# A change to a kernel

A Trainium2 kernel in raw Bass. Each change is traced through the code before it is run; then its result is given, and at the end why.

## The inputs

From the reference program:

~~~python
D_MODEL = 1024
BATCH = 1
SEQ = 512
DEPTH = 2
N_MIXERS = 2
N_A = (DEPTH + 1) // 2
N_B = DEPTH // 2
HG_EXPAND = 128
HG_HEADS = D_MODEL // 128
HG_FDIM = HG_HEADS * HG_EXPAND
HG_VDIM = D_MODEL // HG_HEADS
HG_CHUNK = 64
FOX_HEAD_DIM = 64
FOX_HEADS = D_MODEL // FOX_HEAD_DIM
FOX_BLOCK = 128
D_FF = 4 * D_MODEL
N_MOD = 6
EPS = 1e-6
kernel_name = "hybrid_hgrn2_fox_adaln_block"
_drawn_inputs = setup_inputs
def setup_inputs(seed: int = 0) -> dict:
    key = jax.random.key(seed)
    ks = jax.random.split(key, 20)
    D, F = D_MODEL, HG_FDIM
    nrm = jax.random.normal
    return {
        "x": nrm(ks[0], (BATCH, SEQ, D), jnp.float32),
        "c": nrm(ks[1], (BATCH, D), jnp.float32),
        "w_mod": nrm(ks[2], (DEPTH, D, N_MOD * D), jnp.float32) * (0.5 * D ** -0.5),
        "b_mod": nrm(ks[3], (DEPTH, N_MOD * D), jnp.float32) * 0.02,
        "norm1_w": 1.0 + 0.05 * nrm(ks[4], (DEPTH, D), jnp.float32),
        "norm2_w": 1.0 + 0.05 * nrm(ks[5], (DEPTH, D), jnp.float32),
        "hg_w_in": nrm(ks[6], (N_A, D, 2 * F + 2 * D), jnp.float32) * D ** -0.5,
        "hg_w_out": nrm(ks[7], (N_A, D, D), jnp.float32) * D ** -0.5,
        "hg_lb": 0.5 * nrm(ks[8], (DEPTH + 1, F), jnp.float32),
        "hg_gn_w": 1.0 + 0.05 * nrm(ks[9], (N_A, HG_VDIM), jnp.float32),
        "fox_w_in": nrm(ks[10], (N_B, D, 4 * D + FOX_HEADS), jnp.float32) * D ** -0.5,
        "fox_b_f": jax.random.uniform(ks[11], (N_B, FOX_HEADS), jnp.float32, 1.0, 4.0),
        "fox_qn_w": 1.0 + 0.05 * nrm(ks[12], (N_B, FOX_HEAD_DIM), jnp.float32),
        "fox_kn_w": 1.0 + 0.05 * nrm(ks[13], (N_B, FOX_HEAD_DIM), jnp.float32),
        "fox_w_out": nrm(ks[14], (N_B, D, D), jnp.float32) * D ** -0.5,
        "mlp_w1": nrm(ks[15], (DEPTH, D, D_FF), jnp.float32) * D ** -0.5,
        "mlp_w2": nrm(ks[16], (DEPTH, D_FF, D), jnp.float32) * D_FF ** -0.5,
        "final_w": 1.0 + 0.05 * nrm(ks[17], (D,), jnp.float32),
    }
def setup_inputs(seed=0):
    import zlib
    import numpy as np
    out = dict(_drawn_inputs(seed))
    spreads = {}
    factors = {'norm1_w': 3.949,
     'hg_lb': 8.0,
     'hg_gn_w': 4.854,
     'fox_qn_w': 21.494,
     'fox_kn_w': 8.0,
     'norm2_w': 4.5}
    for name, (base, spread) in spreads.items():
        noise = np.random.default_rng([zlib.crc32(name.encode()), seed]).standard_normal(out[name].shape)
        drawn = base * np.exp(spread * noise) if base else spread * noise
        out[name] = __import__('jax').numpy.asarray(drawn.astype(out[name].dtype))
    for name, factor in factors.items():
        out[name] = (out[name] * factor).astype(out[name].dtype)
    return out
~~~

## The kernel

This version passes the check below. Parts that the changes do not touch are left out, as marked.

~~~python
import numpy as np
import concourse.bass as bass
import concourse.mybir as mybir
from concourse.alu_op_type import AluOpType as ALU
from contextlib import ExitStack
F32 = mybir.dt.float32
F32R = mybir.dt.float32r
BF16 = mybir.dt.bfloat16
U8 = mybir.dt.uint8
ACT = mybir.ActivationFunctionType
AX = mybir.AxisListType
P = 128
T = 512
TT = T // P
D = 1024
KT = D // P
EPS = 1e-6
HEADS = 16
DH = 64
GROUPS = 4
GH = 2
FH = 4
GW = D // GROUPS
FF = 4 * D
HALF = FF // 2 // P
Q_IN, Q_OUT, Q_MLP = 0, 8, 10
LAYER_QUADS = 26
# ... lines 28 to 33 left out
def build(nc, x_t, c_row, stream, mod_rows, w_forget, params, out_t):
    keep = ExitStack()
    with keep:
        def sem(name):
            return keep.enter_context(nc.semaphore(name))
        def sb(name, shape, dt, ctx=keep):
# ... lines 40 to 47 left out
        small = sb("small", [P, 64], F32)
        dots = sb("dots", [P, 4], F32)
        qkw = sb("qkw", [P, 1], F32)
        ident = sb("ident", [P, P], F32)
# ... lines 52 to 57 left out
        den = sb("den", [P, 64], F32)
        meand = sb("meand", [P, 2], F32)
        scr = [sb(f"scr{i}", [P, T], F32) for i in range(2)]
        sqb = sb("sqb", [P, T], F32)
        acc = sb("acc", [P, T], F32)
# ... lines 63 to 76 left out
        y0 = [sb(n, [P, KT, T], F32R, hg) for n in ("y0hi", "y0lo")]
# ... lines 78 to 82 left out
        wfs = [sb(n, [P, D], F32R, mlp0) for n in ("wfhi", "wflo")]
# ... lines 84 to 86 left out
        qkt = [sb(n, [P, TT, GW], F32, fox) for n in ("qt", "kt")]
        qkT = [sb(n, [P, 4, T], F32, fox) for n in ("qT", "kT")]
        vt = sb("vt", [P, TT, 2 * GW], F32, fox)
        gs = sb("gs", [P, 2, T], F32, fox)
        ot = sb("ot", [P, TT, GW], F32, fox)
        prob = sb("prob", [P, 2, T], F32, fox)
        pT = sb("pT", [P, 2, T], F32, fox)
        fb = sb("fb", [P, 2 * FH, T], F32, fox)
        h2 = [sb(n, [P, KT, T], F32R, fox) for n in ("h2hi", "h2lo")]
        y1 = [sb(n, [P, KT, T], F32R, fox) for n in ("y1hi", "y1lo")]
# ... lines 97 to 102 left out
        ps = [keep.enter_context(nc.psum_tensor(f"bank{i}", [P, T], F32)) for i in range(8)]
        raw_in = [sem(f"raw_in{i}") for i in range(4)]
        w_hi, w_lo = sem("w_hi"), sem("w_lo")
        pe_blk = sem("pe_blk")
# ... lines 107 to 118 left out
        x_sq, x_upd = sem("x_sq"), sem("x_upd")
        x_acc = sem("x_acc")
        n_sum, n_var, n_rst, n_dg, n_bc = (sem(n) for n in ("n_sum", "n_var", "n_rst", "n_dg", "n_bc"))
        h_t, h_hi, h_lo = (sem(n) for n in ("h_t", "h_hi", "h_lo"))
        ev_q, ev_f, ev_v, ev_g = (sem(n) for n in ("ev_q", "ev_f", "ev_v", "ev_g"))
# ... lines 124 to 128 left out
        y_t, y_hi, y_lo = (sem(n) for n in ("y_t", "y_hi", "y_lo"))
        ff_r, ff_sq, ff_hi, ff_lo = (sem(n) for n in ("ff_r", "ff_sq", "ff_hi", "ff_lo"))
        f_w, f_wl, f_pe, f_ln, f_out, f_dram = (
            sem(n) for n in ("f_w", "f_wl", "f_pe", "f_ln", "f_out", "f_dram"))
        f_bc = [sem(f"f_bc{i}") for i in range(2)]
        fx_q, fx_v, fx_g = (sem(n) for n in ("fx_q", "fx_v", "fx_g"))
        fss = sem("fss")
        f_var, f_rst, f_nrm, f_tr, f_te = (sem(n) for n in ("f_var", "f_rst", "f_nrm", "f_tr", "f_te"))
        s_pe, s_ns, s_p, s_tr, s_pt, s_pv, s_rd, s_o = (
            sem(n) for n in ("s_pe", "s_ns", "s_p", "s_tr", "s_pt", "s_pv", "s_rd", "s_o"))
        ot_tr = sem("ot_tr")
        fy_t, fy_hi, fy_lo = (sem(n) for n in ("fy_t", "fy_hi", "fy_lo"))
        out_t_ready, out_done = sem("out_t_ready"), sem("out_done")
        NORM_SQ = [1, 2, 4, 5, 7]
        UPD = [0, KT, 3 * KT, 4 * KT]
        NORM_BANKS = [ps[2:4]] + [ps[6:8]] * 4
        DG = [sqb, acc]
        UNITS = FH * TT
        full = [[i] for i in range(10)] + [[10, 11], [12, 13], [14, 15]]
        HALVES = [full] * (GROUPS - 1) + [[[0], [1], [2], [3]] + [[]] * 9]
# ... lines 149 to 155 stand in the diff
        def col(t, i):
            return t[:, bass.ds(i, 1)]
# ... lines 158 to 164 stand in the diff
            sp.dma_start(par[:, :], params).then_inc(par_in, 16)
            sp.dma_start(cb[:, :], c_row.partition_broadcast(P)).then_inc(c_in, 16)
            sp.dma_start(x[:, :, :], x_t).then_inc(x_in, 16)
            def first_rows(k):
                rows = mod_rows[0:2 * KT].rearrange("(h m) p k -> p h m k", h=2)
                sp.dma_start(modf[:, :, :].rearrange("p (h m) k -> p h m k", h=2)[:, :, k, :],
                             rows[:, :, k, :]).then_inc(modf_in[k], 16)
            def weight(quad, j):
                sp.dma_start(raw[:, j, :], stream[bass.ds(quad * 4 + j, 1)].rearrange("b p n -> (b p) n")
# ... lines 174 to 191 left out
            def both(first, end, ahead):
                with sp.Fori(first, end) as q:
# ... lines 194 to 197 left out
            def alone(first, end):
                with sp.Fori(first, end) as q:
# ... lines 200 to 213 left out
        def _(act):
            def hi_ahead(quad, j):
                act.wait_ge(pe_blk, quad * 4 + j + 1)
                act.wait_ge(raw_in[j], quad * 16 + 32)
                S.activation(whi[:, j, :], raw[:, j, :], ACT.Copy).then_inc(w_hi, 1)
            def norm(n, h, shift, first=False):
                for k in range(KT):
                    act.wait_ge(h_t, n * KT + k + 1)
                    S.activation(h[0][:, k, :], scr[k % 2][:, :], ACT.Identity,
                                 bias=mod[:, shift + k:shift + k + 1]).then_inc(h_hi, 1)
            act.wait_ge(c_in, 16)
            S.activation(cb[:, :], cb[:, :], ACT.Silu).then_inc(cact, 1)
            act.wait_ge(lb_mx, 1)
            S.activation(lbc[:, 24:48], lbc[:, 0:24], ACT.Exp).then_inc(lb_ex, 1)
            act.wait_ge(x_in, 16)
            for k in range(KT):
                if k:
                    act.wait_ge(x_acc, k)
                S.activation(sqb[:, :], x[:, k, :], ACT.Square).then_inc(x_sq, 1)
            for j in range(4):
                act.wait_ge(raw_in[j], 16)
                S.activation(whi[:, j, :], raw[:, j, :], ACT.Copy).then_inc(w_hi, 1)
            norm(0, h0, SH1)
            def hg_dense(s, b):
# ... lines 238 to 240 left out
                act.wait_ge(pe_blk, n + 1)
                if b < 2:
                    S.activation(hgate[:, j, :], ps[6 + j][:, :], ACT.Silu).then_inc(ev_g, 1)
                elif b < 4:
                    if g >= 2:
                        act.wait_ge(y_t, 2 * (g - 2) + 2)
                    S.activation(hq[:, at, :], ps[4 + j][:, :], ACT.Silu).then_inc(ev_q, 1)
                elif b < 6:
                    S.activation(hf[:, at, :], ps[6 + j][:, :], ACT.Sigmoid)
                    S.activation(hk[:, at, :], ps[6 + j][:, :], ACT.Sigmoid, scale=-1.0).then_inc(ev_f, 1)
                elif b == 7:
                    for i in range(2):
                        S.activation(hv[:, 2 * i:2 * i + 2, GW * (g % 2):GW * (g % 2) + GW],
                                     ps[4 + i][:, :].rearrange("p (t v) -> p t v", v=GW), ACT.Copy).then_inc(ev_v, 1)
                hi_ahead(n // 4, n % 4)
            def hg_core(s, slot):
                p0 = 2 * (s % 2)
                if slot == 9:
                    for j in range(GH):
                        act.wait_ge(lvl, 20 * s + 18 + 2)
                        S.activation(hf[:, p0 + j, :], ps[j][:, :], ACT.Copy)
                        S.activation(hk[:, p0 + j, 256:512], ps[2][:, 256 * j:256 * j + 256], ACT.Copy).then_inc(off, 1)
                elif slot == 10:
                    for j in range(GH):
                        act.wait_ge(o_pe, 2 * s + j + 1)
                        S.activation(hk[:, p0 + j, :], ps[3 - j][:, :], ACT.Square)
                        S.activation(hq[:, p0 + j, :], ps[3 - j][:, :], ACT.Copy).then_inc(o_ev, 1)
                elif slot == 12:
                    for j in range(GH):
                        act.wait_ge(y_t, 2 * s + j + 1)
                        S.activation(y0[0][:, 2 * s + j, :], scr[j][:, :], ACT.Copy).then_inc(y_hi, 1)
            for b in range(2, 8):
                hg_dense(-1, b)
            for s in range(GROUPS):
                for slot, ends in enumerate(ENDS[s]):
                    hg_core(s, slot)
                    for b in ends:
                        hg_dense(s, b)
            def residual(quads, q0, per, sq0, first):
                def body(q, last):
                    for j in range(4):
                        if not last:
                            hi_ahead(q0 + q, j)
                        if j % per == per - 1:
                            n = q * (4 // per) + j // per
                            act.wait_ge(x_upd, sq0 + n + 1)
                            act.wait_ge(x_acc, sq0 + n + KT)
                            S.activation(sqb[:, :], tile(x, n), ACT.Square).then_inc(x_sq, 1)
                n_loop = quads - (1 if first else 0)
                with act.Fori(0, n_loop) as q:
                    body(q, False)
                if first:
                    body(quads - 1, True)
            def mlp(layer, a, n_norm, h, sq0):
                base = layer * LAYER_QUADS + Q_MLP
                for half in range(2):
                    with act.Fori(0, 4) as q:
                        for j in range(4):
                            act.wait_ge(pe_blk, (q + base + 8 * half) * 4 + j + 1)
# ... lines 300 to 302 left out
                            S.activation(scr[j % 2][:, :], ps[j][:, :], ACT.Relu).then_inc(ff_r, 1)
                            hi_ahead(q + base + 8 * half, j)
                            act.wait_ge(ff_sq, ff_n + 1)
                            S.activation(tile(a[0], q * 4 + j), scr[j % 2][:, :], ACT.Copy).then_inc(ff_hi, 1)
                    residual(4, base + 8 * half + 4, 2, sq0 + KT * half, layer == 1 and half == 1)
            residual(2, Q_OUT, 1, 0, False)
# ... lines 309 to 311 left out
            S.activation(wfs[0][:, :], wf[:, :], ACT.Copy).then_inc(f_w, 1)
            norm(2, h2, 48 + SH1)
            act.wait_ge(f_pe, 1)
            S.activation(sqb[:, :], ps[0][:, :], ACT.Abs, bias=par[:, C_BF:C_BF + 1]).then_inc(ac, 1)
            act.wait_ge(ac, 1)
            S.activation(sqb[:, :], sqb[:, :], ACT.Exp, scale=-1.0).then_inc(ac, 1)
            act.wait_ge(ac, 2)
# ... lines 319 to 325 stand in the diff
                              fscr[FH * g:FH * g + FH, :].partition_broadcast(P)).then_inc(f_bc[g % 2], 16)
            def fox_dense(s, b):
                n = 4 * L + 6 + 8 * s + b
                g = s + 1
                act.wait_ge(pe_blk, n + 1)
                if b < 2:
                    S.activation(gs[:, b, :], ps[6 + b][:, :], ACT.Sigmoid).then_inc(fx_g, 1)
                elif b in (3, 5):
# ... lines 334 to 343 stand in the diff
                elif b == 7:
                    for i in range(2):
# ... lines 346 to 385 stand in the diff
            mlp(1, a1, 3, h3, 4 * KT)
        @block.gpsimd
        def _(pool):
            G.memset(ident[:, :], 0.0).then_inc(gp, 1)
            G.memset(mhalf[:, :], -0.5).then_inc(gp, 1)
            G.memset(ones[:, :], 1.0)
# ... lines 392 to 394 left out
            G.affine_select(out=ident[:, :], in_=ident[:, :], compare_op=ALU.not_equal, fill=1.0,
                            base=0, pattern=[[-1, P]], channel_multiplier=1).then_inc(gp, 1)
            pool.wait_ge(gp, 3)
            G.tensor_copy(identb[:, :], ident[:, :]).then_inc(gp, 1)
# ... lines 399 to 405 left out
            for lv in range(MASKED):
                pool.wait_ge(gp, n)
                if lv:
                    m = 1 << (lv - 1)
                    nb = P // (2 * m)
                    v = scr[1][:, 0:P].rearrange("p (b h m) -> p b h m", h=2, m=m)
# ... lines 412 to 420 left out
                    G.tensor_copy(masks[:, lv, :], scr[1][:, 0:P]).then_inc(gp, 1)
                    n += 4
            pool.wait_ge(gp, n)
            G.memset(scr[1][:, 0:1], 0.0).then_inc(masked, 1)
# ... lines 425 to 427 left out
            def root(ready, ready_at, n, done, at=0):
                pool.wait_ge(ready, ready_at)
                G.tensor_tensor(rst[:, at:at + n], ssq[:, at:at + n], mhalf[:, 0:n], ALU.pow).then_inc(done, 1)
            root(n_var, 1, TT, n_rst)
# ... lines 432 to 437 left out
            for s in range(GROUPS):
                p0 = 2 * (s % 2)
                for slot, ends in enumerate(ENDS[s]):
                    if 1 <= slot < SPLITS - 1:
                        m = 1 << (slot - 1)
                        shape = [P, T // (2 * m), m]
                        for j in range(GH):
                            kv = hk[:, p0 + j, :].rearrange("p (b h m) -> p b h m", h=2, m=m)
                            tv = hf[:, p0 + j, :].rearrange("p (b h m) -> p b h m", h=2, m=m)
                            pool.wait_ge(lvl, 20 * s + 2 * slot + j + 1)
# ... lines 448 to 450 left out
                            if not last:
                                pool.wait_ge(kread, 14 * s + 2 * (slot - 1) + j + 1)
                                pool.wait_ge(qup, 18 * s + 2 * slot + j + 1)
# ... lines 454 to 467 left out
            L = LAYER_QUADS
# ... lines 469 to 483 left out
        def _(pe):
            def split(quad, j):
                pe.wait_ge(w_hi, quad * 4 + j + 1)
                pe.wait_ge(w_lo, quad * 4 + j + 1)
            def product(out, w, k, hh, first, last):
                wh, wl = whi[:, w, P * k:P * k + P], wlo[:, w, P * k:P * k + P]
                PE.matmul(out, wh, hh[0], start=first, stop=False)
                PE.matmul(out, wh, hh[1], start=False, stop=False)
                return PE.matmul(out, wl, hh[0], start=False, stop=last)
            def feature_block(quad, j, bank, h, k0=0, first=True, last=True):
                split(quad, j)
                for k in range(KT):
                    mm = product(ps[bank][:, :], j, k, [h[0][:, k0 + k, :], h[1][:, k0 + k, :]],
                                 first and k == 0, last and k == KT - 1)
                mm.then_inc(pe_blk, 1)
            def norm(n):
                sums, spread = NORM_BANKS[n]
                pe.wait_ge(x_acc, KT * NORM_SQ[n])
                for t in range(TT):
                    mm = PE.matmul(sums[:, t:t + 1], cols(acc, t), meand[:, 0:1], start=True, stop=True)
                mm.then_inc(n_sum, 1)
                pe.wait_ge(n_dg, n + 1)
                for t in range(TT):
                    mm = PE.matmul(cols(spread, t), ones[:, :], cols(sqb, t), start=True, stop=True)
                mm.then_inc(n_bc, 1)
            pe.wait_ge(consts, 1)
            norm(0)
            def half_feature(n, half, bank, h):
                if half == 0:
                    split(n // 4, n % 4)
                for k in range(4 * half, 4 * half + 4):
                    mm = product(ps[bank][:, :], n % 4, k, [h[0][:, k, :], h[1][:, k, :]], k == 0, k == KT - 1)
                if half:
                    mm.then_inc(pe_blk, 1)
            def quarter_token(n, quarter, bank, h):
# ... lines 519 to 521 left out
                for k in (2 * quarter, 2 * quarter + 1):
                    w0 = slice(GW * (k % 4), GW * (k % 4) + GW)
                    for t in range(TT):
# ... lines 525 to 528 left out
                        mm = PE.matmul(o, hh, wlo[:, j, w0], start=False, stop=k == KT - 1, skip_group_check=True)
                if quarter % 2:
                    mm.then_inc(pe_blk, 1)
            def hg_half(s, i):
                b, half = i // 2, i % 2
                n, g, j = 6 + 8 * s + b, s + 1, b % 2
                if half == 0:
                    if b < 2:
                        pe.wait_ge(ev_f, 2 * s + j + 1)
                    elif b < 4 and g:
                        pe.wait_ge(ev_v, 2 * (g - 1) + 2)
                    elif b in (4, 5) and g:
                        pe.wait_ge(ev_g, 2 * s + j + 1)
# ... lines 542 to 547 left out
            def together(jobs, h, ready):
                for k in range(KT):
                    pe.wait_ge(h_lo, ready + k + 1)
                    for quad, j, bank in jobs:
                        if k == 0:
                            split(quad, j)
                        mm = product(ps[bank][:, :], j, k, [h[0][:, k, :], h[1][:, k, :]], k == 0, k == KT - 1)
                        if k == KT - 1:
                            mm.then_inc(pe_blk, 1)
# ... lines 557 to 559 left out
            def hg_core(s, slot):
                p0 = 2 * (s % 2)
                for j in range(GH):
                    kk, qq = hk[:, p0 + j, :], hq[:, p0 + j, :]
                    if slot < SPLITS:
                        lv = slot
# ... lines 566 to 575 left out
                        if lv < MASKED:
                            for t in range(TT):
                                mm = PE.matmul(cols(ps[j], t), cols(kk, t), cols(qq, t), start=True, stop=True)
                        elif lv == 8:
                            PE.matmul(cols(ps[j], 0), cols(kk, 0), cols(qq, 1), start=True, stop=True)
                            mm = PE.matmul(cols(ps[j], 3), cols(kk, 2), cols(qq, 3), start=True, stop=True)
                        else:
                            PE.matmul(ps[j][:, 128:384], cols(kk, 0), qq[:, 256:512], start=True, stop=True)
                            mm = PE.matmul(ps[2][:, 256 * j:256 * j + 256], cols(kk, 1), qq[:, 256:512],
                                           start=True, stop=True)
                        mm.then_inc(lvl, 1)
                    elif slot == 10:
                        pe.wait_ge(off, 2 * s + GH)
                        if j == 0:
                            pe.wait_ge(ev_v, 2 * s + 2)
                        o, at = ps[3 - j], p0 + j
                        v = [hv[:, t, P * at:P * at + P] for t in range(TT)]
                        f_, k_ = hf[:, at, :], hk[:, at, :]
                        parts = [(0, P, v[0], cols(adiag[:, j, :], 0)), (P, T, v[0], f_[:, 0:384]),
                                 (256, T, v[1], k_[:, 256:512]), (384, T, v[2], f_[:, 384:512])]
                        parts += [(P * t, P * t + P, v[t], cols(adiag[:, j, :], t)) for t in range(1, TT)]
                        for i, (a, b, lhs, rhs) in enumerate(parts):
                            mm = PE.matmul(o[:, a:b], lhs, rhs, start=i == 0, stop=i == len(parts) - 1,
                                           skip_group_check=True)
                        mm.then_inc(o_pe, 1)
                    elif slot == 11:
                        pe.wait_ge(o_ev, 2 * s + j + 1)
                        for t in range(TT):
                            mm = PE.matmul(ps[0][:, 4 * j + t:4 * j + t + 1], cols(kk, t), meand[:, 1:2],
                                           start=True, stop=True)
                        if j == GH - 1:
                            mm.then_inc(g_sum, 1)
                    else:
                        pe.wait_ge(g_dg, 2 * s + j + 1)
# ... lines 610 to 627 stand in the diff
                    first = 0
                    if half == 0:
                        if layer:
                            pe.wait_ge(ff_r, 32 * layer)
                        together([(base, j, j) for j in range(2)], h, KT * n)
                        for j in range(2, 4):
                            feature_block(base, j, j, h)
                        first = 1
                    with pe.Fori(first, 4) as q:
                        for j in range(4):
                            pe.wait_ge(ff_r, q * 4 + (32 * layer + 16 * half + j - 3))
                            feature_block(q + base + 8 * half, j, j, h)
                    with pe.Fori(0, 4) as q:
                        for j in range(4):
                            if j % 2 == 0:
                                pe.wait_ge(x_upd, q * 2 + (UPD[2 * layer + 1] + KT * half + j // 2 - 1))
                            if j < 2:
# ... lines 645 to 664 stand in the diff
                if half == 0:
                    if b < 2:
                        pe.wait_ge(fx_q, 4 * s + 4)
                    elif b == 2 and g:
                        pe.wait_ge(fx_v, 2 * g)
                    elif b == 4 and g:
                        pe.wait_ge(fx_g, 2 * g)
                    elif b == 6:
                        pe.wait_ge(fx_q, 4 * g + 2)
                if b < 2:
# ... lines 675 to 694 stand in the diff
                          start=True, stop=False, skip_group_check=True)
                PE.matmul(o[:, n - P:n], identb[:, :], causal[:, :],
                          start=False, stop=True, skip_group_check=True).then_inc(s_pe, 1)
            def transposes(s, u):
# ... lines 699 to 705 stand in the diff
            def values(s, u):
                a, i = divmod(u, TT)
                pe.wait_ge(s_pt, UNITS * s + u + 1)
                if i == 0:
                    pe.wait_ge(s_o, FH * s + a)
                    pe.wait_ge(fy_t, 2 * s)
                v0 = GW * (s % 2) + DH * a
                for t in range(i + 1):
                    mm = PE.matmul(ps[2][:, DH * i:DH * i + DH], cols(pT[:, u % 2, :], t),
                                   vt[:, t, v0:v0 + DH], start=t == 0, stop=t == i)
                mm.then_inc(s_pv, 1)
            def turn_o(s):
                pe.wait_ge(s_o, FH * s + FH)
                for f in range(2):
# ... lines 720 to 731 stand in the diff
                    if u + 1 < UNITS:
                        scores(s, u + 1)
# ... lines 734 to 751 stand in the diff
        @block.vector
        def _(dve):
            chain = [0]
            def link(ins):
                chain[0] += 1
                ins.then_inc(dv, 1)
# ... lines 758 to 760 left out
            def diagonals(dst, roots):
                return V.tensor_tensor(dst.rearrange("p (t q) -> p t q", q=P),
                                       ident[:, :].unsqueeze(1).broadcast_to([P, TT, P]),
                                       roots.unsqueeze(2).broadcast_to([P, TT, P]), ALU.mult)
            def root_of_x(n):
                dve.wait_ge(n_sum, n + 1)
                eps_var(NORM_BANKS[n][0][:, 0:TT], TT).then_inc(n_var, 1)
                dve.wait_ge(n_rst, n + 1)
                diagonals(sqb[:, :], rst[:, 0:TT]).then_inc(n_dg, 1)
                dve.wait_ge(n_bc, n + 1)
            def t_of(n, k, gain0):
                if n * KT + k >= 2:
                    dve.wait_ge(h_lo, n * KT + k - 1)
                V.scalar_tensor_tensor(out=scr[k % 2][:, :], in0=x[:, k, :], scalar=gain[:, gain0 + k:gain0 + k + 1],
                                       in1=NORM_BANKS[n][1][:, :], op0=ALU.mult, op1=ALU.mult).then_inc(h_t, 1)
            def lower(n, k, h, shift):
                dve.wait_ge(h_hi, n * KT + k + 1)
                V.scalar_tensor_tensor(out=h[1][:, k, :], in0=scr[k % 2][:, :],
                                       scalar=mod[:, shift + k:shift + k + 1],
                                       in1=h[0][:, k, :].bitcast(F32), op0=ALU.add,
                                       op1=ALU.subtract).then_inc(h_lo, 1)
# ... lines 782 to 788 left out
            def modulation(mq, j):
# ... lines 790 to 793 left out
                V.tensor_tensor_reduce(out=mring[:, s, :], in0=mring[:, s, :], in1=cb[:, :], scale=1.0, scalar=0.0,
                                       op0=ALU.mult, op1=ALU.add, accum_out=dots[:, j:j + 1]).then_inc(mod_used, 1)
# ... lines 796 to 809 left out
            link(V.tensor_tensor(small[:, 0:8], lb[0], lb[1], ALU.max))
# ... lines 811 to 833 left out
            for k in range(KT):
# ... lines 835 to 837 left out
                V.tensor_tensor(acc[:, :], acc[:, :], sqb[:, :], ALU.add).then_inc(x_acc, 1)
# ... lines 839 to 859 left out
            def hg_core(s, slot):
                p0 = 2 * (s % 2)
                lv, m = slot, 1 << max(slot - 1, 0)
                for j in range(GH):
                    q, f = hq[:, p0 + j, :], hf[:, p0 + j, :]
                    if slot < SPLITS - 1:
                        dve.wait_ge(lvl, 20 * s + 2 * lv + j + 1)
                        bank = ps[j][:, :].rearrange("p (t q) -> p t q", q=P)
                        ad = adiag[:, j, :].rearrange("p (t q) -> p t q", q=P)
                        if lv == 0:
                            V.tensor_tensor(q, q, f, ALU.mult).then_inc(qup, 1)
                            V.tensor_tensor(ad, bank, ident[:, :].unsqueeze(1).broadcast_to([P, TT, P]),
# ... lines 872 to 877 left out
                        if lv < MASKED:
                            V.copy_predicated(ad, masks[:, lv, :].unsqueeze(1).broadcast_to([P, TT, P]),
                                              bank).then_inc(sel, 1)
                    elif slot == 10:
                        dve.wait_ge(o_ev, 2 * s + j + 1)
                        dve.wait_ge(ev_g, 2 * s + j + 1)
                        V.tensor_tensor(hgate[:, j, :], hgate[:, j, :], q, ALU.mult).then_inc(hgo, 1)
                if slot == 11:
# ... lines 886 to 890 left out
                elif slot == 12:
                    for j in range(GH):
                        dve.wait_ge(g_bc, 2 * s + j + 1)
                        dve.wait_ge(hgo, 2 * s + j + 1)
                        if s:
                            dve.wait_ge(y_lo, 2 * s + j - 1)
                        V.scalar_tensor_tensor(out=scr[j][:, :], in0=hgate[:, j, :], scalar=par[:, C_GN:C_GN + 1],
                                               in1=ps[1 + 2 * j][:, :], op0=ALU.mult, op1=ALU.mult).then_inc(y_t, 1)
                    for j in range(GH):
                        half_y(2 * s + j, scr[j], y_hi, y_lo, y0)
            for b in range(2, 8):
                hg_dense(-1, b)
            for s in range(GROUPS):
                for slot, ends in enumerate(ENDS[s]):
                    hg_core(s, slot)
                    for b in ends:
                        hg_dense(s, b)
            def residual(quads, q0, per, gate, upd0, start_at):
                link(V.memset(acc[:, :], 0.0))
                def add(n, base):
                    dve.wait_ge(x_sq, n + (base + 1))
                    dve.wait_ge(x_acc, n + base)
                    V.tensor_tensor(acc[:, :], acc[:, :], sqb[:, :], ALU.add).then_inc(x_acc, 1)
# ... lines 914 to 920 stand in the diff
                        if per == 2 and start_at is not None:
                            for s in range(2):
                                modulation(q + start_at, j + s)
                        add(n, upd0 + KT)
            def mlp(layer, a, gate, upd0):
                base = layer * LAYER_QUADS + Q_MLP
                for half in range(2):
                    with dve.Fori(0, 4) as q:
                        for j in range(4):
                            n = q * 4 + (32 * layer + 16 * half + j)
                            dve.wait_ge(ff_r, n + 1)
                            V.tensor_tensor(scr[j % 2][:, :], scr[j % 2][:, :], scr[j % 2][:, :], ALU.mult).then_inc(ff_sq, 1)
# ... lines 933 to 935 left out
                            V.tensor_tensor(tile(a[1], q * 4 + j), scr[j % 2][:, :], tile(a[0], q * 4 + j).bitcast(F32),
                                            ALU.subtract).then_inc(ff_lo, 1)
                    residual(4, base + 8 * half + 4, 2, gate, upd0 + KT * half,
# ... lines 939 to 942 left out
            residual(2, Q_OUT, 1, G1, 0, None)
# ... lines 944 to 950 left out
            V.tensor_tensor(wfs[1][:, :], wf[:, :], wfs[0][:, :].bitcast(F32), ALU.subtract).then_inc(f_wl, 1)
            norm(2, h2, 2 * KT, 48 + SH1)
            dve.wait_ge(f_pe, 1)
            link(V.memset(acc[:, :], 1.0))
            dve.wait_ge(ac, 1)
            link(V.tensor_scalar(scr[0][:, :], ps[0][:, :], par[:, C_BF:C_BF + 1], 0.0, ALU.add, ALU.min))
            dve.wait_ge(f_ln, 1)
            link(V.tensor_tensor(scr[1][:, :], sqb[:, :], scr[0][:, :], ALU.subtract))
            V.tensor_tensor_scan(out=acc[:, :], data0=acc[:, :], data1=scr[1][:, :], initial=0.0,
                                 op0=ALU.mult, op1=ALU.add).then_inc(f_out, 1)
            def sums(g, w):
# ... lines 962 to 968 stand in the diff
                                ALU.mult, ALU.add).then_inc(f_var, 1)
            def normed(g, w):
                dve.wait_ge(f_rst, 2 * g + w + 1)
                for i in range(2):
                    v = qkt[w][:, 2 * i:2 * i + 2, :].rearrange("p t (a d) -> p (t a) d", d=DH)
                    V.tensor_tensor(v, v, rst[:, 16 * w + 8 * i:16 * w + 8 * i + 8].unsqueeze(2).broadcast_to([P, 8, DH]),
                                    ALU.mult).then_inc(f_nrm, 1)
            def scored(c):
                dve.wait_ge(s_pe, c + 1)
                if c >= 2:
                    dve.wait_ge(s_p, c - 1)
            def biased(s, u):
                a, i = divmod(u, TT)
                n, c = P * (i + 1), UNITS * s + u
                V.tensor_tensor_reduce(out=scr[u % 2][:, 0:n], in0=ps[bank_of(s, u, 0)][:, 0:n],
                                       in1=fb[:, FH * (s % 2) + a, 0:n], scale=-1.0, scalar=3e38,
                                       op0=ALU.add, op1=ALU.min, accum_out=small[:, c:c + 1]).then_inc(s_ns, 1)
            def turned(s, u):
                n, c = P * (u % TT + 1), UNITS * s + u
                dve.wait_ge(s_tr, c + 1)
                if c >= 2:
                    dve.wait_ge(s_pv, c - 1)
                V.tensor_copy(pT[:, u % 2, 0:n], ps[bank_of(s, u, 1)][:, 0:n]).then_inc(s_pt, 1)
            def head_out(s, a):
                c = UNITS * s + TT * a
                dve.wait_ge(s_pv, c + TT)
                V.reciprocal(rst[:, 32 + 4 * a:36 + 4 * a], den[:, c:c + TT]).then_inc(s_rd, 1)
# ... lines 996 to 998 left out
                V.tensor_tensor(ot[:, :, DH * a:DH * a + DH],
                                ps[2][:, 0:TT * DH].rearrange("p (t d) -> p t d", d=DH),
                                rst[:, 32 + 4 * a:36 + 4 * a].unsqueeze(2).broadcast_to([P, TT, DH]),
                                ALU.mult).then_inc(s_o, 1)
            def gated(s):
                for f in range(2):
                    dve.wait_ge(ot_tr, 2 * s + f + 1)
                    dve.wait_ge(fx_g, 2 * s + 2)
                    V.tensor_tensor((acc, sqb)[f][:, :], ps[2 + f][:, :], gs[:, f, :], ALU.mult).then_inc(fy_t, 1)
            def y_lower(s):
                for f in range(2):
                    half_y(2 * s + f, (acc, sqb)[f], fy_hi, fy_lo, y1)
# ... lines 1011 to 1013 left out
            for s in range(GROUPS):
                dve.wait_ge(f_bc[s % 2], 16 * (s // 2 + 1))
                scored(UNITS * s)
                V.memset(dots[:, 0:1], 0.0)
                biased(s, 0)
                for u in range(UNITS):
                    if u + 1 < UNITS:
                        scored(UNITS * s + u + 1)
                    turned(s, u)
                    if u + 1 < UNITS:
                        biased(s, u + 1)
                    if s and u == 0:
                        gated(s - 1)
                    if s and u == 1:
                        y_lower(s - 1)
                    if u % TT == 1 and u > TT:
# ... lines 1030 to 1038 stand in the diff
            y_lower(GROUPS - 1)
            dve.wait_ge(fy_lo, KT)
            residual(2, LAYER_QUADS + Q_OUT, 1, 48 + G1, 3 * KT, None)
            norm(3, h3, 3 * KT, 48 + SH2)
            mlp(1, a1, 48 + G2, 4 * KT)
            root_of_x(4)
            for k in range(KT):
# ... lines 1046 to 1048 left out
def _laid_out(i):
    def feature_block(w, n):
        return w[:, P * n:P * n + P].reshape(KT, P, P).transpose(1, 0, 2).reshape(P, D)
# ... lines 1052 to 1056 left out
    for layer in range(2):
        def gate_blocks(g):
            w = (hg_in, fox_in)[layer]
            return [feature_block(w, 24 + 2 * g + j) for j in range(2)]
        for g in range(GROUPS):
            if g:
                blocks += gate_blocks(g - 1)
            if layer == 0:
                for part in (0, 1):
                    blocks += [feature_block(hg_in, 8 * part + 2 * g + j) for j in range(2)]
# ... lines 1067 to 1070 left out
        blocks += gate_blocks(GROUPS - 1)
        w_out = i["hg_w_out" if layer == 0 else "fox_w_out"][0]
        blocks += [feature_block(w_out, n) for n in range(KT)]
        w1, w2 = i["mlp_w1"][layer], i["mlp_w2"][layer]
        for half in range(2):
            blocks += [feature_block(w1, HALF * half + n) for n in range(HALF)]
            for n in range(KT):
                for s in range(2):
                    k0 = D * (2 * half + s)
                    blocks.append(feature_block(w2[k0:k0 + D], n))
# ... lines 1081 to 1086 left out
    bias = np.zeros((P, 1), np.float32)
    bias[0:HEADS, 0] = i["fox_b_f"][0]
    twice = [np.concatenate([i[n][0], i[n][0]])[:, None] for n in ("fox_qn_w", "fox_kn_w")]
    params = np.concatenate(
        [columns(i["norm1_w"].reshape(-1)), columns(i["norm2_w"].reshape(-1)), columns(i["final_w"]),
         columns(i["hg_lb"].reshape(-1)), i["hg_gn_w"][0][:, None], *twice, bias,
         columns(i["b_mod"].reshape(-1))], axis=1)
    x_t = np.ascontiguousarray(i["x"][0].T).reshape(KT, P, T).transpose(1, 0, 2)
    return {"x_t": x_t, "c_row": i["c"], "stream": stream, "mod_rows": mod_rows,
            "w_forget": feature_block(gate, 0), "params": params}
# ... lines 1097 to 1110 left out
~~~

## The check

Each version is built for the chip and then run in the instruction-level simulator with its race detector on. The run must end, and the outputs must be finite and agree with the reference within bounds. A version can fail by a data race, a semaphore race, a deadlock, NaN or inf, wrong values, a read of memory that it has not written, or a refusal by the build. The simulator fills memory that was never written with NaN and refuses most reads of bytes that still belong to an earlier tile. The race detector takes semaphore waits and drains, with what follows from them, as order. Queue order serves between TensorE's matmuls and transposes, except in the row-tile case below; on another engine it does not order a compute instruction's write after an earlier compute instruction's read, whatever the distance. It also counts as data races, when nothing orders them, two engines on one PSUM bank and 32-partition quadrant, reads included; two matmuls from different row tiles of one tiling mode into one bank and quadrant; and two Pool instructions in which different Q7 cores both read or both write the same 16 partitions, the cores being counted from each operand's start partition. A wait on an engine's compute instruction covers its earlier compute instructions. Most reads of SBUF or PSUM bytes last written under another tensor's name are refused, padding included.

## Change 1, to the kernel above

~~~diff
--- before.py
+++ after.py
@@ -149,7 +149,11 @@
         ENDS = [[[i // 2 for i in slot if i % 2] for slot in step] for step in HALVES]
         FHALVES = [[[u] for u in range(UNITS)]] * (GROUPS - 1) + [[[0], [1], [2], [3]] + [[]] * (UNITS - 4)]
         FENDS = [[[i // 2 for i in slot if i % 2] for slot in step] for step in FHALVES]
-        TURN_Q = 12
+        TURNS = {12: (0, 0), 13: (0, 1), 15: (1, 0)}
+        TURN_LAST = 2
+        EARLY = KT - KT // GROUPS
+        HPIECES = [0, 0, 0, 0, 2, 2, 2, 2, 2, 2, 4, 4, 4]
+        FPIECES = [0, 0, 0, 0] + [1, 1, 1, 1, 1, 1, 1, 1, 1, 2, 2, 2]
         V, S, G, PE = nc.vector, nc.scalar, nc.gpsimd, nc.tensor
         def tile(t, i):
             return t[:, bass.ds(i, 1), :].rearrange("p o n -> p (o n)")
@@ -158,7 +162,7 @@
         def cols(t, i):
             return t[:, P * i:P * (i + 1)]
         def bank_of(s, u, what):
-            return what + (4 if s == GROUPS - 1 and u % 2 and what < 2 else 0)
+            return 3 if s == GROUPS - 1 and what == 0 and u % 2 and u > 2 else what
         block = keep.enter_context(nc.Block())
         @block.sync
         def _(sp):
@@ -319,7 +323,6 @@
             S.activation(sqb[:, :], sqb[:, :], ACT.Ln, bias=1.0).then_inc(f_ln, 1)
             act.wait_ge(f_out, 1)
             act.dma_start(fscr, acc[0:HEADS, :]).then_inc(f_dram, 16)
-            act.wait_ge(f_dram, 16)
             L = LAYER_QUADS
             def forget(g):
                 act.dma_start(fb[:, FH * (g % 2):FH * (g % 2) + FH, :],
@@ -334,10 +337,11 @@
                     w = (b - 3) // 2
                     for i in range(2):
                         c = 4 * g + 2 * w + i
-                        act.wait_ge(fss, c)
+                        if c > 1:
+                            act.wait_ge(fss, c - 1)
                         if g:
                             act.wait_ge(f_tr, 4 * (g - 1) + 2 * w + 2)
-                        S.activation(sqb[:, :], ps[4 + 2 * w + i][:, :], ACT.Square)
+                        S.activation((sqb, acc)[i][:, :], ps[4 + 2 * w + i][:, :], ACT.Square)
                         S.activation(qkt[w][:, 2 * i:2 * i + 2, :],
                                      ps[4 + 2 * w + i][:, :].rearrange("p (t v) -> p t v", v=GW),
                                      ACT.Copy).then_inc(fx_q, 1)
@@ -346,40 +350,43 @@
                         S.activation(vt[:, 2 * i:2 * i + 2, GW * (g % 2):GW * (g % 2) + GW],
                                      ps[4 + i][:, :].rearrange("p (t v) -> p t v", v=GW), ACT.Copy).then_inc(fx_v, 1)
                 hi_ahead(n // 4, n % 4)
-            def turned_out(g, w):
+            def turned_out(g, w, f):
                 scale = (qkw[:, 0:1], par[:, C_KN:C_KN + 1])[w]
-                for f in range(2):
-                    act.wait_ge(f_tr, 4 * g + 2 * w + f + 1)
-                    S.activation(qkT[w][:, 2 * (g % 2) + f, :], ps[3][:, :], ACT.Copy, scale=scale).then_inc(f_te, 1)
+                act.wait_ge(f_tr, 4 * g + 2 * w + f + 1)
+                S.activation(qkT[w][:, 2 * (g % 2) + f, :], ps[3][:, :], ACT.Copy, scale=scale).then_inc(f_te, 1)
             def y_upper(s):
                 for f in range(2):
                     act.wait_ge(fy_t, 2 * s + f + 1)
                     S.activation(y1[0][:, 2 * s + f, :], (acc, sqb)[f][:, :], ACT.Copy).then_inc(fy_hi, 1)
+            fox_dense(-1, 2)
+            act.wait_ge(f_dram, 16)
             forget(0)
-            for b in range(2, 8):
+            for b in range(3, 8):
                 fox_dense(-1, b)
-            turned_out(0, 0)
-            turned_out(0, 1)
+                if b in (5, 6):
+                    turned_out(0, 0, b - 5)
+            turned_out(0, 1, 0)
             for s in range(GROUPS):
                 if s + 1 < GROUPS:
                     if s >= 1:
                         act.wait_ge(s_ns, UNITS * s)
                     forget(s + 1)
-                for u in range(UNITS):
+                for u in range(UNITS + 1):
                     n, c = P * (u % TT + 1), UNITS * s + u
-                    act.wait_ge(s_ns, c + 1)
-                    if c >= 2:
-                        act.wait_ge(s_tr, c - 1)
-                    S.activation(prob[:, u % 2, 0:n], scr[u % 2][:, 0:n], ACT.Exp, scale=-1.0,
-                                 bias=small[:, c:c + 1], accum_out=den[:, c:c + 1]).then_inc(s_p, 1)
+                    if u < UNITS:
+                        act.wait_ge(s_ns, c + 1)
+                        if c >= 2:
+                            act.wait_ge(s_tr, c - 1)
+                        S.activation(prob[:, u % 2, 0:n], scr[u % 2][:, 0:n], ACT.Exp, scale=-1.0,
+                                     bias=small[:, c:c + 1], accum_out=den[:, c:c + 1]).then_inc(s_p, 1)
                     if s and u == 1:
                         y_upper(s - 1)
-                    if s + 1 < GROUPS and u == TURN_Q + 1:
-                        turned_out(s + 1, 0)
-                    for b in FENDS[s][u]:
+                    if u == TURN_LAST + 1:
+                        turned_out(s, 1, 1)
+                    for b in FENDS[s][u - 1] if u else []:
                         fox_dense(s, b)
-                if s + 1 < GROUPS:
-                    turned_out(s + 1, 1)
+                    if s + 1 < GROUPS and u - 1 in TURNS:
+                        turned_out(s + 1, *TURNS[u - 1])
             y_upper(GROUPS - 1)
             residual(2, L + Q_OUT, 1, 3 * KT, False)
             norm(3, h3, 48 + SH2)
@@ -610,18 +617,34 @@
                         for t in range(TT):
                             mm = PE.matmul(cols(ps[1 + 2 * j], t), ones[:, :], cols(DG[j], t), start=True, stop=True)
                         mm.then_inc(g_bc, 1)
+            def w_out_begin(quad, y, first, end):
+                for i in range(first, end):
+                    j, k = divmod(i, EARLY)
+                    if k == 0:
+                        split(quad, j)
+                    product(ps[4 + j][:, :], j, k, [y[0][:, k, :], y[1][:, k, :]], k == 0, False)
+            def w_out(quad, y, y_done, upd0):
+                pe.wait_ge(*y_done)
+                for j in range(4):
+                    for k in range(EARLY, KT):
+                        mm = product(ps[4 + j][:, :], j, k, [y[0][:, k, :], y[1][:, k, :]], False, k == KT - 1)
+                    mm.then_inc(pe_blk, 1)
+                for j in range(4):
+                    pe.wait_ge(x_upd, upd0 + j + 1)
+                    feature_block(quad + 1, j, 4 + j, y)
+            done = 0
             for s in range(GROUPS):
                 for slot, halves in enumerate(HALVES[s]):
                     hg_core(s, slot)
                     for i in halves:
                         hg_half(s, i)
-            def w_out(quad, y, y_done, upd0):
-                pe.wait_ge(*y_done)
-                with pe.Fori(0, 2) as q:
-                    for j in range(4):
-                        pe.wait_ge(x_upd, q * 4 + (upd0 + j - 3)) if upd0 + j - 3 > 0 else (
-                            pe.wait_ge(x_upd, q * 4))
-                        feature_block(q + quad, j, j, y)
+                    if s == GROUPS - 1 and HPIECES[slot]:
+                        if done == 0:
+                            pe.wait_ge(y_lo, EARLY)
+                            pe.wait_ge(ev_g, 2 * GROUPS)
+                            pe.wait_ge(ev_v, 2 * GROUPS)
+                        w_out_begin(Q_OUT, y0, done, done + HPIECES[slot])
+                        done += HPIECES[slot]
             def mlp(layer, h, a, n):
                 base = layer * LAYER_QUADS + Q_MLP
                 for half in range(2):
@@ -645,20 +668,11 @@
                                 pe.wait_ge(ff_lo, 32 * layer + 16 * half + KT * (j + 1))
                             feature_block(q + base + 8 * half + 4, j, 4 + j // 2, a, k0=KT * (j % 2),
                                           first=j % 2 == 0, last=j % 2 == 1)
-            w_out(Q_OUT, y0, (y_lo, 8), 0)
+            w_out(Q_OUT, y0, (y_lo, KT), 0)
             norm(1)
             mlp(0, h1, a0, 1)
             norm(2)
-            pe.wait_ge(f_wl, 1)
-            for k in range(KT):
-                pe.wait_ge(h_lo, 2 * KT + k + 1)
-                wh, wl = cols(wfs[0], k), cols(wfs[1], k)
-                PE.matmul(ps[0][:, :], wh, h2[0][:, k, :], start=k == 0, stop=False)
-                PE.matmul(ps[0][:, :], wh, h2[1][:, k, :], start=False, stop=False)
-                mm = PE.matmul(ps[0][:, :], wl, h2[0][:, k, :], start=False, stop=k == KT - 1)
-            mm.then_inc(f_pe, 1)
             L = LAYER_QUADS
-            pe.wait_ge(f_out, 1)
             def fox_half(s, i):
                 b, half = i // 2, i % 2
                 n, g = 4 * L + 6 + 8 * s + b, s + 1
@@ -675,20 +689,21 @@
                     half_feature(n, half, 6 + b, h2)
                 else:
                     quarter_token(n, (i - 4) % 4, (4, 6, 4)[(b - 2) // 2], h2)
-            def turn(g, w):
+            def turn(g, w, f):
                 pe.wait_ge(f_nrm, 4 * g + 2 * w + 2)
-                for f in range(2):
-                    if g or w or f:
-                        pe.wait_ge(f_te, 4 * g + 2 * w + f)
-                    for t in range(TT):
-                        mm = PE.transpose(cols(ps[3], t), cols(qkt[w][:, t, :], f), ident[:, :])
-                    mm.then_inc(f_tr, 1)
+                if g or w or f:
+                    pe.wait_ge(f_te, 4 * g + 2 * w + f)
+                for t in range(TT):
+                    mm = PE.transpose(cols(ps[3], t), cols(qkt[w][:, t, :], f), ident[:, :])
+                mm.then_inc(f_tr, 1)
             def scores(s, u):
                 a, i = divmod(u, TT)
                 r, f = DH * (a % 2), 2 * (s % 2) + a // 2
                 c = UNITS * s + u
+                if u == TT * 2:
+                    pe.wait_ge(f_te, 4 * s + 4)
                 if c >= 1:
-                    pe.wait_ge(s_ns, c if s < GROUPS - 1 or u < 2 else c - 1)
+                    pe.wait_ge(s_ns, c if s < GROUPS - 1 or u < 3 else c - 1)
                 n = P * (i + 1)
                 o = ps[bank_of(s, u, 0)]
                 PE.matmul(o[:, 0:n], qkT[0][r:r + DH, f, P * i:P * i + P], qkT[1][r:r + DH, f, 0:n],
@@ -699,7 +714,7 @@
                 c = UNITS * s + u
                 pe.wait_ge(s_p, c + 1)
                 if c >= 1:
-                    pe.wait_ge(s_pt, c if s < GROUPS - 1 or u < 2 else c - 1)
+                    pe.wait_ge(s_pt, c)
                 for t in range(u % TT + 1):
                     mm = PE.transpose(cols(ps[bank_of(s, u, 1)], t), cols(prob[:, u % 2, :], t), ident[:, :])
                 mm.then_inc(s_tr, 1)
@@ -720,12 +735,26 @@
                     for t in range(TT):
                         mm = PE.transpose(cols(ps[2 + f], t), cols(ot[:, t, :], f), ident[:, :])
                     mm.then_inc(ot_tr, 1)
-            for i in range(4, 16):
+            pe.wait_ge(f_wl, 1)
+            for kk in range(KT // 2):
+                pe.wait_ge(h_lo, 2 * KT + 2 * kk + 2)
+                for k in (2 * kk, 2 * kk + 1):
+                    wh, wl = cols(wfs[0], k), cols(wfs[1], k)
+                    PE.matmul(ps[0][:, :], wh, h2[0][:, k, :], start=k == 0, stop=False)
+                    PE.matmul(ps[0][:, :], wh, h2[1][:, k, :], start=False, stop=False)
+                    mm = PE.matmul(ps[0][:, :], wl, h2[0][:, k, :], start=False, stop=k == KT - 1)
+                if kk == KT // 2 - 1:
+                    mm.then_inc(f_pe, 1)
+                fox_half(-1, 4 + kk)
+            for i in range(8, 16):
                 fox_half(-1, i)
-            turn(0, 0)
-            turn(0, 1)
+                if i in (11, 13):
+                    turn(0, 0, (i - 11) // 2)
+            turn(0, 1, 0)
+            pe.wait_ge(f_out, 1)
+            done = 0
             for s in range(GROUPS):
-                pe.wait_ge(f_te, 4 * s + 4)
+                pe.wait_ge(f_te, 4 * s + 3)
                 pe.wait_ge(fx_v, 2 * s + 2)
                 scores(s, 0)
                 for u in range(UNITS):
@@ -734,18 +763,25 @@
                     transposes(s, u)
                     for i in FHALVES[s][u]:
                         fox_half(s, i)
+                    if s == GROUPS - 1 and FPIECES[u]:
+                        if done == 0:
+                            pe.wait_ge(fy_lo, EARLY)
+                            pe.wait_ge(fx_g, 2 * GROUPS)
+                        w_out_begin(L + Q_OUT, y1, done, done + FPIECES[u])
+                        done += FPIECES[u]
                     if s and u == 0:
                         turn_o(s - 1)
                     if u >= 1:
                         values(s, u - 1)
-                    if s + 1 < GROUPS and u == TURN_Q:
-                        turn(s + 1, 0)
+                    if u == TURN_LAST:
+                        turn(s, 1, 1)
+                    if s + 1 < GROUPS and u in TURNS:
+                        turn(s + 1, *TURNS[u])
                 values(s, UNITS - 1)
-                if s + 1 < GROUPS:
-                    turn(s + 1, 1)
-                else:
-                    turn_o(s)
-            w_out(L + Q_OUT, y1, (fy_lo, 8), UPD[2])
+            w_out_begin(L + Q_OUT, y1, done, done + 4)
+            turn_o(GROUPS - 1)
+            w_out_begin(L + Q_OUT, y1, done + 4, 4 * EARLY)
+            w_out(L + Q_OUT, y1, (fy_lo, KT), UPD[2])
             norm(3)
             mlp(1, h3, a1, 3)
             norm(4)
@@ -914,7 +950,7 @@
                 with dve.Fori(0, quads) as q:
                     for j in range(0, 4, per):
                         n = q * (4 // per) + j // per
-                        bank = j if per == 1 else 4 + j // 2
+                        bank = 4 + j // per
                         dve.wait_ge(pe_blk, (q + q0) * 4 + j + per)
                         V.scalar_tensor_tensor(out=tile(x, n), in0=ps[bank][:, :], scalar=col(mod, n + gate),
                                                in1=tile(x, n), op0=ALU.mult, op1=ALU.add).then_inc(x_upd, 1)
@@ -962,7 +998,7 @@
                 for i in range(2):
                     dve.wait_ge(fx_q, 4 * g + 2 * w + i + 1)
                     V.tensor_reduce(out=ssq[:, 16 * w + 8 * i:16 * w + 8 * i + 8],
-                                    in_=sqb[:, :].rearrange("p (a d) -> p a d", d=DH), axis=AX.X,
+                                    in_=(sqb, acc)[i][:, :].rearrange("p (a d) -> p a d", d=DH), axis=AX.X,
                                     op=ALU.add).then_inc(fss, 1)
                 dve.wait_ge(fss, 4 * g + 2 * w + 2)
                 V.tensor_scalar(ssq[:, 16 * w:16 * w + 16], ssq[:, 16 * w:16 * w + 16], 1.0 / DH, EPS,
@@ -1030,9 +1066,9 @@
                         head_out(s, u // TT - 1)
                     if s + 1 < GROUPS:
                         for w in range(2):
-                            if u == 7 + 4 * w:
+                            if u == 8 + 4 * w:
                                 sums(s + 1, w)
-                            if u == 9 + 4 * w:
+                            if u == 10 + 4 * w:
                                 normed(s + 1, w)
                 head_out(s, FH - 1)
             gated(GROUPS - 1)
~~~

### Trace

**Step 1. The hunks in order.**
- Constants: `TURN_Q` goes. `TURNS = {12: (0, 0), 13: (0, 1), 15: (1, 0)}`, `TURN_LAST = 2`, `EARLY = 6`, `HPIECES` and `FPIECES` come.
- `bank_of`: in the last group, odd scores with `u > 2` use `ps[3]`; transposes always use `ps[1]`. Before, banks 4 and 5 served.
- ACT prelude: the `f_dram` wait moves after `fox_dense(-1, 2)`.
- ACT squares: alternate `sqb` and `acc`, with `fss` wait `c - 1`.
- ACT `turned_out(g, w, f)`: one half per call; dense work is delayed by one unit.
- PE `w_out_begin` and `w_out`: early w_out partial sums for k = 0..5 in `ps[4..7]`.
- PE forget gate: interleaved with `fox_half(-1, 4..7)`.
- PE `turn(g, w, f)` and `scores`: an `f_te` wait at u = 8, an `s_ns` wait relaxed from u = 3 in the last group; `transposes` wait `s_pt >= c`.
- PE fox loop: pieces, `turn(s, 1, 1)` at u = 2, and the tail.
- DVE: residual bank `4 + j // per`; `sums` reads `(sqb, acc)[i]`; `sums` and `normed` run one unit later.

**Step 2. Do the HGRN pieces fit?** HPIECES sums to 4·0 + 6·2 + 3·4 = 24 = 4·EARLY, so each of j = 0..3 receives k = 0..5 before `w_out` adds k = 6, 7 with `start=False`. Banks 4 to 7 were last read by the dense evacuations; `pe.wait_ge(ev_g, 2 * GROUPS)` and `pe.wait_ge(ev_v, 2 * GROUPS)` cover those of the gate and value blocks, and ACT finishes its earlier ones in between. `y_lo >= 6` needs groups 0 to 2, which end before s = 3. Four separate banks hold four open groups, so no `start` clears another's bits. The second quad waits `x_upd >= upd0 + j + 1`, which is the DVE read of bank 4 + j. Sound.

**Step 3. Is `acc` free when ACT squares into it?** In the prelude the scan writes `acc` and a DMA reads it. ACT waits `f_out`, issues the DMA, then waits `f_dram >= 16` before b = 3, so write and read are both complete. Trips: c = 0 and c = 1 need no earlier reduce; c = 2 writes `sqb` after `fss >= 1`, which is the reduce of c = 0; c = 7 writes `acc` after `fss >= 6`, the reduce of c = 5. The alternation holds.

**Step 4. Does `acc` clash with `gated` and `y_lower`?** In group s, `gated(s-1)` writes `acc` and `sqb` at DVE u = 0 and `y_lower(s-1)` reads them at u = 1. ACT squares for b = 3 fall at ACT u = 8, after waiting `s_ns` for unit 8, a DVE instruction issued later than `y_lower`. That wait covers the reads. In the other direction `sums` waits `fss` on its own reduces before `gated` overwrites. No race here.

**Step 5. Forget gate in the prelude.** kk = 0 waits `h_lo >= 18`, then `fox_half(-1, 4)` uses k = 0, 1; kk = 3 waits 24 and uses k = 6, 7. The token banks are 4 and 5, while the norm's spread is in bank 7 and the gate in bank 0, so DVE's norm reads do not meet them. Bank 6 is first used at i = 12, after all of h2 exists. `scores(0, 0)` rewrites `ps[0]` after `f_out`, which follows both readers. Nothing wrong.

**Step 6. Turn timing in the middle groups.** For s = 0: b = 3 ends at PE u = 7, ACT handles it at u = 8, DVE `sums(1, 0)` at 8, `normed(1, 0)` at 10, PE `turn(1, 0, 0)` at 12. For w = 1: b = 5 ends at 11, sums at 12, normed at 14, turn at 15. Every wait points to earlier work. `turn(s, 1, 1)` at u = 2 is read first by scores of unit 8, behind `f_te >= 4 * s + 4`. No cycle appears.

**Step 7. Who owns `ps[3]` in the last group?** For s = 3 `bank_of(3, 3, 0)` returns 3, since 3 is odd and above 2. `turn_o(2)` used `ps[3]` at u = 0 and `gated(2)` reads it. `scores(3, 3)` waits only `s_ns >= 48 + 3 - 1 = 50`, which comes from `biased(3, 1)`, issued before `gated(2)`. But `values(3, 0)` at PE u = 1 waited `fy_t >= 6`, so `gated(2)` is done. That entry is closed.

**Step 8. Does `turn(3, 1, 1)` find `ps[3]` empty?** PE trip u = 2, in printed order: `scores(s, u + 1)` = `scores(3, 3)` writes `ps[3][:, 0:512]`; `transposes(3, 2)` waits `s_p >= 51` and `s_pt >= 50`; `fox_half(3, 2)` waits `fx_q >= 16`; `values(3, 1)` waits `s_pt >= 50`; then `if u == TURN_LAST: turn(s, 1, 1)` writes all four column blocks of `ps[3]`.
Its waits are `f_nrm >= 16` and `f_te >= 15`. `f_nrm` 16 comes from `normed(3, 1)` in group 2, and `f_te` 15 was already waited for at the start of group 3.
The reader of the scores is `biased(3, 3)`, with `in0=ps[bank_of(s, u, 0)][:, 0:n]`, n = 512. DVE runs it at its u = 2, after `turned(3, 2)`, which waits `s_tr >= 51`, the signal of `transposes(3, 2)`. So DVE reads bank 3 after that signal while PE goes on to write bank 3 after the same signal. PE's latest DVE evidence is `s_pt >= 50` and `s_ns >= 50`; `biased(3, 3)` is `s_ns` = 52. Nothing orders the transposes after the read.

**Step 9. Same bank, next use.** ACT `turned_out(3, 1, 1)` reads `ps[3]` at its u = 3, after `s_p` for unit 3. `scores(3, 5)` at PE u = 4 writes `ps[3]` after `s_ns >= 52`, and `f_te >= 16` is not waited for until unit 8. `transposes(3, 3)` waits `s_p >= 52`, which is the Exp before `turned_out`, not `turned_out` itself. A second unordered pair, PE against ACT.

**Step 10. Remaining places.** FPIECES sums to 4·0 + 9·1 + 3·2 = 15; the tail adds 4 and then 5, giving 24. `fy_lo >= 6` at u = 4 needs `y_lower(2)` at DVE u = 1. The residual bank `4 + j // per` gives 4..7 for per 1 and 4, 5 for per 2, matching the writers. These agree.

**Step 11. Weighing.** The PSUM skill page says that two engines on the same bank and quadrant need semaphore order, and the hardware does not arbitrate. In step 8 the PE write and the DVE read of bank 3 have none on any schedule; the scores of unit 3 may also be overwritten, so values would be damaged as well. No deadlock was found that would come earlier. The forecast is a data race on `ps[3]` in the last fox group at u = 2.

Verdict before the run: it fails with a data race (chance of passing: 4 in 100).

### Result

The version failed with a data race.

~~~text
PsumBankConflict: PSUM bank conflict (core 0): DVE READ(bank3) and the earlier PE WRITE(bank3) both use PSUM bank 3, partitions 0-31, and nothing orders them: the earlier instruction is PE instruction #4917 and engine DVE is only synchronized with PE instructions through #4899.
Prior Instruction I-7445 :  PE Matmult out=[dt.float32@bank3_set+384:[[512, 128], [1, 128]]] in=[dt.float32@ident_set:[[128, 128], [1, 128]], dt.float32@kt_set+896:[[1024, 128], [1, 128]]] start_tensor_calc=True stop_tensor_calc=True is_transpose=True tile_size=(128, 128) tile_position=(0, 0)  update:S[f_tr]++1
Current Instruction I-10089 : DVE TENSOR_TENSOR_REDUCE_ADD_MIN out=[dt.float32@scr1_set:[[512, 128], [1, 512]], dt.float32@small_set+51:[[64, 128], [1, 1]]] in=[dt.float32@bank3_set:[[512, 128], [1, 512]], dt.float32@fb_set+2048:[[4096, 128], [1, 512]], 300000000000000000000000000000000000000, -1] isa_opcode=174 verify=True op_name=TENSOR_TENSOR_REDUCE_ADD_MIN rd1_en=True subdim=0 shape=CustomDveShape.TTSS imm2=0.0 row=2 perf_max=0 stateful=False 
~~~

## Trying a fix

Steps 8 and 9 found it: PE #4917 (I-7445) is the block at +384 of `turn(3, 1, 1)`, f_tr; I-10089 is `biased(3, 3)`, small column 51. The repair keeps bank 3 from scores until unit 5, ordered after `turned_out(3, 1, 1)`, and restores full `s_ns` counts before that.

~~~diff
--- before.py
+++ after.py
@@ -163,5 +163,5 @@
             return t[:, P * i:P * (i + 1)]
         def bank_of(s, u, what):
-            return 3 if s == GROUPS - 1 and what == 0 and u % 2 and u > 2 else what
+            return 3 if s == GROUPS - 1 and what == 0 and u % 2 and u > TURN_LAST + 2 else what
         block = keep.enter_context(nc.Block())
         @block.sync
@@ -701,8 +701,8 @@
                 r, f = DH * (a % 2), 2 * (s % 2) + a // 2
                 c = UNITS * s + u
-                if u == TT * 2:
+                if u == (TURN_LAST + 3 if s == GROUPS - 1 else TT * 2):
                     pe.wait_ge(f_te, 4 * s + 4)
                 if c >= 1:
-                    pe.wait_ge(s_ns, c if s < GROUPS - 1 or u < 3 else c - 1)
+                    pe.wait_ge(s_ns, c if s < GROUPS - 1 or u < TURN_LAST + 3 else c - 1)
                 n = P * (i + 1)
                 o = ps[bank_of(s, u, 0)]
~~~

Units 3 and 4 of the last group now share bank 0 and wait for every earlier `biased`. Unit 5 writes bank 3 after `f_te` reaches 16, so both readers are done. That count comes from ACT at u = 3, which needs only PE work up to u = 2, so no cycle is expected. The remaining risk is a second fault in the pieces, in the shared `acc`, or in left-out lines that the first fault hid. Chance of passing: 85 in 100.

The patched version passed the check.

The pass confirms that the printed race is gone and no other fault shows in this check; the patched version was not run on a chip. The patch cures: units 3 and 4 need the full `s_ns` counts in one bank, and unit 5 needs `f_te` 16. It gives up the alternation of banks at unit 3. No run tested the three changed lines separately.

## Why change 1 failed

The PSUM page of the Trainium skill asks for semaphore order between engines on one bank and quadrant. Before the change, odd scores of the last group used bank 4 and no turn ran there; the change puts `scores(3, 3)` and then `turn(3, 1, 1)` in `ps[3]`, with no wait between them that covers `biased(3, 3)`. On a chip, a TensorE write meeting a VectorE read raises an error and spoils the data. Even without a collision, the transposes could replace unread scores (not run).

The trace in hindsight. The forecast was right. Step 8 decided it, and its waits recount correctly: 51 on `s_p`, 50 on `s_pt`, 16, 15 and 52. It is false in calling 50 PE's latest DVE evidence: the Exp behind `s_p` 51 waited for `s_ns` 51, so `biased(3, 2)` is covered too, which is still one short of 52.

Step 5 is false in "Bank 6 is first used at i = 12". For i = 8, b = 4 and `(4, 6, 4)[(b - 2) // 2]` gives 6; i = 12 goes back to bank 4. Its conclusion stands, since i = 8 comes after the kk loop.

Step 9's second pair, `scores(3, 5)` against `turned_out(3, 1, 1)`, recounts correctly but is not named by the message. In the patched version unit 5 still writes `ps[3]`, now behind `f_te` 16. Step 2 rests partly on left-out lines of `hg_half`. The pass supports the closings in steps 2 to 6 and 10. It does not test step 7's, since there `scores(3, 3)` stays in `ps[0]`; that closing rests on the `fy_t` 6 wait in `values(3, 0)`.

To carry over. When a change gives a PSUM bank a second user for part of a loop, list every write to that bank in issue order, across trips too, and require before each that the waits, direct or through other engines, cover the readers of the previous contents.
